# First V unit of the attention layer: PSUM placement, waits and transpose interleaving at the down-projection boundary

A Trainium2 kernel in raw Bass, reviewed for correctness before it was run.

## The reference

~~~python
import jax, jax.numpy as jnp
from jax import lax
import numpy as np
D_MODEL = 1024
BATCH = 1
SEQ = 1024
DEPTH = 2
N_MIXERS = 2
N_LAYERS_A = (DEPTH + 1) // 2
N_LAYERS_B = DEPTH // 2
D_FF = 4 * D_MODEL
EPS = 1e-6
CHUNK = 128
A_WIDTH = 2 * D_MODEL
A_GROUPS = 8
A_GROUP_DIM = A_WIDTH // A_GROUPS
B_HEADS = 16
B_HEAD_DIM = D_MODEL // B_HEADS
Q_BLOCK = 128
kernel_name = "hybrid_gmlp_stickbreaking_trunk"
def rms_norm(x, g):
    xf = x.astype(jnp.float32)
    y = xf * lax.rsqrt(jnp.mean(xf * xf, axis=-1, keepdims=True) + EPS)
    return (y * g.astype(jnp.float32)).astype(x.dtype)
def layer_norm(x, g, b):
    xf = x.astype(jnp.float32)
    mu = jnp.mean(xf, axis=-1, keepdims=True)
    xc = xf - mu
    y = xc * lax.rsqrt(jnp.mean(xc * xc, axis=-1, keepdims=True) + EPS)
    return (y * g.astype(jnp.float32) + b.astype(jnp.float32)).astype(x.dtype)
def chunked_gmlp(x, w_in, v_g, v_b, w_s, b_s, w_out):
    bn, s, _ = x.shape
    z = jax.nn.gelu(x @ w_in, approximate=False)
    u, v = jnp.split(z, 2, axis=-1)
    v = layer_norm(v, v_g, v_b)
    nc = s // CHUNK
    v = v.reshape(bn, nc, CHUNK, A_GROUPS, A_GROUP_DIM)
    causal = jnp.tril(jnp.ones((CHUNK, CHUNK), dtype=bool))
    w_causal = jnp.where(causal[None], w_s, jnp.zeros_like(w_s)).astype(v.dtype)
    mixed = jnp.einsum('gts,bcsgd->bctgd', w_causal, v)
    mixed = mixed + b_s.T.astype(v.dtype)[None, None, :, :, None]
    gated = u * mixed.reshape(bn, s, A_WIDTH)
    return gated @ w_out
def stick_breaking_attention(x, w_qkv, w_out):
    bn, s, _ = x.shape
    qkv = (x @ w_qkv).reshape(bn, s, 3, B_HEADS, B_HEAD_DIM)
    q, k, v = qkv[:, :, 0], qkv[:, :, 1], qkv[:, :, 2]
    scale = B_HEAD_DIM ** -0.5
    outs = []
    for blk in range(s // Q_BLOCK):
        q0 = blk * Q_BLOCK
        kv_len = q0 + Q_BLOCK
        qb = q[:, q0:kv_len]
        kb = k[:, :kv_len]
        vb = v[:, :kv_len]
        z = jnp.einsum('bthd,bshd->bhts', qb, kb).astype(jnp.float32) * scale
        t_pos = q0 + jnp.arange(Q_BLOCK)[:, None]
        s_pos = jnp.arange(kv_len)[None, :]
        causal = s_pos < t_pos
        log_keep = jnp.where(causal, jax.nn.log_sigmoid(-z), 0.0)
        survive = lax.cumsum(log_keep, axis=log_keep.ndim - 1, reverse=True) - log_keep
        log_a = jax.nn.log_sigmoid(z) + survive
        a = jnp.where(causal, jnp.exp(log_a), 0.0)
        outs.append(jnp.einsum('bhts,bshd->bthd', a.astype(vb.dtype), vb))
    o = jnp.concatenate(outs, axis=1).reshape(bn, s, D_MODEL)
    return o @ w_out
def squared_relu_mlp(x, w1, w2):
    return jnp.square(jax.nn.relu(x @ w1)) @ w2
def setup_inputs(seed: int = 0) -> dict:
    key = jax.random.key(seed)
    ks = jax.random.split(key, 16)
    f32 = jnp.float32
    def nrm(k, shape, scale):
        return jax.random.normal(k, shape, f32) * scale
    x = jax.random.normal(ks[0], (BATCH, SEQ, D_MODEL), f32)
    norm_mix_pre = 1.0 + nrm(ks[1], (DEPTH, D_MODEL), 0.02)
    norm_mix_post = 1.0 + nrm(ks[2], (DEPTH, D_MODEL), 0.02)
    norm_ffn_pre = 1.0 + nrm(ks[3], (DEPTH, D_MODEL), 0.02)
    norm_ffn_post = 1.0 + nrm(ks[4], (DEPTH, D_MODEL), 0.02)
    a_w_in = nrm(ks[5], (N_LAYERS_A, D_MODEL, 2 * A_WIDTH), D_MODEL ** -0.5)
    a_v_g = 1.0 + nrm(ks[6], (N_LAYERS_A, A_WIDTH), 0.02)
    a_v_b = nrm(ks[7], (N_LAYERS_A, A_WIDTH), 0.02)
    a_w_s = nrm(ks[8], (N_LAYERS_A, A_GROUPS, CHUNK, CHUNK), CHUNK ** -0.5)
    a_b_s = 1.0 + nrm(ks[9], (N_LAYERS_A, A_GROUPS, CHUNK), 0.01)
    a_w_out = nrm(ks[10], (N_LAYERS_A, A_WIDTH, D_MODEL), A_WIDTH ** -0.5)
    b_w_qkv = nrm(ks[11], (N_LAYERS_B, D_MODEL, 3 * D_MODEL), D_MODEL ** -0.5)
    b_w_out = nrm(ks[12], (N_LAYERS_B, D_MODEL, D_MODEL), D_MODEL ** -0.5)
    mlp_w1 = nrm(ks[13], (DEPTH, D_MODEL, D_FF), D_MODEL ** -0.5)
    mlp_w2 = nrm(ks[14], (DEPTH, D_FF, D_MODEL), D_FF ** -0.5)
    return {"x": x, "norm_mix_pre": norm_mix_pre, "norm_mix_post": norm_mix_post,
            "norm_ffn_pre": norm_ffn_pre, "norm_ffn_post": norm_ffn_post,
            "a_w_in": a_w_in, "a_v_g": a_v_g, "a_v_b": a_v_b, "a_w_s": a_w_s,
            "a_b_s": a_b_s, "a_w_out": a_w_out, "b_w_qkv": b_w_qkv, "b_w_out": b_w_out,
            "mlp_w1": mlp_w1, "mlp_w2": mlp_w2}
def reference(x, norm_mix_pre, norm_mix_post, norm_ffn_pre, norm_ffn_post,
              a_w_in, a_v_g, a_v_b, a_w_s, a_b_s, a_w_out,
              b_w_qkv, b_w_out, mlp_w1, mlp_w2):
    for i in range(DEPTH):
        h = rms_norm(x, norm_mix_pre[i])
        j = i // N_MIXERS
        if i % N_MIXERS == 0:
            m = chunked_gmlp(h, a_w_in[j], a_v_g[j], a_v_b[j], a_w_s[j], a_b_s[j], a_w_out[j])
        else:
            m = stick_breaking_attention(h, b_w_qkv[j], b_w_out[j])
        x = x + rms_norm(m, norm_mix_post[i])
        h = rms_norm(x, norm_ffn_pre[i])
        f = squared_relu_mlp(h, mlp_w1[i], mlp_w2[i])
        x = x + rms_norm(f, norm_ffn_post[i])
    return x
_drawn_inputs = setup_inputs
def setup_inputs(seed=0):
    import zlib
    import numpy as np
    out = dict(_drawn_inputs(seed))
    spreads = {}
    factors = {'norm_mix_post': 2.898,
     'norm_ffn_pre': 3.342,
     'norm_ffn_post': 10.38,
     'a_v_g': 33.901,
     'a_v_b': 33.476,
     'a_b_s': 49.698}
    for name, (base, spread) in spreads.items():
        noise = np.random.default_rng([zlib.crc32(name.encode()), seed]).standard_normal(out[name].shape)
        drawn = base * np.exp(spread * noise) if base else spread * noise
        out[name] = __import__('jax').numpy.asarray(drawn.astype(out[name].dtype))
    for name, factor in factors.items():
        out[name] = (out[name] * factor).astype(out[name].dtype)
    return out
~~~

## The kernel before

This version passed the check below.

Parts that the change does not touch are left out, as marked.

~~~python
from contextlib import ExitStack
import concourse.bass as bass
import concourse.mybir as mybir
from concourse.alu_op_type import AluOpType as ALU
F32, F32R, BF16 = mybir.dt.float32, mybir.dt.float32r, mybir.dt.bfloat16
ACT = mybir.ActivationFunctionType
P = 128
D = 1024
TOK = 1024
NT = TOK // P
KT = D // P
FF = 4 * D
AW = 2 * D
GROUPS = 8
UC = 256
US = KT * UC
HALF = 512
HEADS, HD = 16, 64
EPS = 1e-6
SCALE = HD ** -0.5
MASKED = -1.0e30
PASSES = ((0, 0), (0, 1), (1, 0))
CH_A, CH_M = AW // UC, FF // UC
U_V = 0
U_A = U_V + AW // UC
U_V2 = U_A + 2 * CH_A
U_QK = U_V2 + D // UC
U_O = U_QK + 2 * D // UC
U_END = U_O + D // UC
FI_V = 0
FI_A = FI_V + NT * AW // UC
FI_V2 = FI_A + 4 * CH_A
FI_QK = FI_V2 + NT * D // UC
FI_O = FI_QK + 4 * 2 * D // UC
FI_END = FI_O + NT * D // UC
HB = 2 * NT
BI_SET = 0
BI_A = BI_SET + 4
BI_END = BI_A + 4 * CH_A + 16 * (CH_A - 1)
TAIL = BI_A + 20 * (CH_A - 2) + 8
AI_A = 0
# ... lines 42 to 49 left out
UP = up_order()
UP_N = len(UP)
UP_AT = places(UP)
LEAVE = [x for x in UP[:8] if x != (1, 2)] + [(1, 2)] + UP[8:]
COPY_AT = places([x for x in UP if x[1] in (1, 5, 6)])
SUM_AT = places([x for x in LEAVE if x[1] in (3, 2, 7)])
OUT_AT = places([x for x in LEAVE if x[1] in (3, 2, 7, 4)])
COPY_N, SUM_N, OUT_N = len(COPY_AT), len(SUM_AT), len(OUT_AT)
ASUM_AT = places([(c, s) for c, p in UP if p in (4, 7) for s in ((4,) if p == 4 else (3, 1, 2))])
ASUM_N = len(ASUM_AT)
UP_BANK = {0: dict(A=0, B=1, C=5, D=4), 1: dict(A=6, B=7, C=2, D=3)}
CHAIN = {1: "A", 6: "A", 7: "A", 4: "A", 5: "C", 3: "C", 2: "B"}
W_ORDER = (1, 2, 4, 3)
W_OF = {5: 1, 6: 2, 3: 4, 7: 3}
W_SUM_N = 4 * (CH_M - 1)
SLOT = {2: 0, 3: 1, 1: 2, 7: 3, 4: 4, 5: 5, 6: 6}
HALF_T = NT // 2
QUADS = [(p, t) for t in range(HALF_T) for p in (1, 2)]
QUADS += [(p, i) for i in (0, 1) for p in (5, 6, 3, 7, 4)]
QUADS += [(p, i) for p in (5, 6, 3, 7, 4) for i in (2, 3)]
QUAD_AT = places(QUADS)
QUAD_N = len(QUADS)
# ... lines 72 to 75 left out
KU = 4
UNITS = CH_M // KU
DOWN_P = (1, 5, 6, 3, 2, 7, 4)
STEPS = 7 * UNITS
# ... lines 80 to 85 left out
DOWN = down_order()
DOWN_N = len(DOWN)
DOWN_AT = places(DOWN)
# ... lines 89 to 93 left out
DOWN_FREE = {0: OUT_AT[(CH_M - 2, 4)] + 1, 1: OUT_AT[(CH_M - 2, 2)] + 1, 2: OUT_AT[(CH_M - 1, 3)] + 1,
# ... lines 95 to 124 left out
QP = NT // 2
GH = QP * (QP + 1) // 2
ORDER = (0, 1, 3, 2)
# ... lines 128 to 134 left out
def build(nc, x, g_mix_pre, g_mix_post, g_ffn_pre, g_ffn_post, w_in, v_g, v_b, w_s, b_s, w_aout,
          w_qkv, w_bout, w1, w2, out):
    ctx = ExitStack()
    with ctx:
        def sem(name):
            return ctx.enter_context(nc.semaphore(name))
        place = [-(-nc.sbuf_base // 64) * 64]
        def at(name, shape, dt, offset=None):
            size = 4 if dt != BF16 else 2
            for s in shape[1:]:
# ... lines 145 to 208 left out
        H = [{p: [kb(f"h{layer}_{p}{s}", [P, 4, HALF], F32R, k + 8 * n) for n, s in enumerate(("hi", "lo"))]
              for p, k in zip((1, 5, 6, 3, 2, 7, 4), ks)}
             for layer, ks in enumerate(((168, 0, 16, 32, 48, 96, 112), (168, 0, 16, 32, 96, 48, 112)))]
        W = {p: [kb(f"wu_{p}{s}", [P, 4, P], F32R, 136 + 4 * k + 2 * n) for n, s in enumerate(("hi", "lo"))]
             for k, p in enumerate((1, 2, 5, 6, 3, 7, 4))}
        raw1 = [kb("raw1_0", [P, KT, P], F32, 164), kb("raw1_1", [P, KT, P], F32, 64)]
        S = {1: at("s1", [P, 4, P], F32, o_mix), 2: kb("s2", [P, 4, P], F32, 216), 3: kb("s3", [P, 4, P], F32, 212), 4: kb("s4", [P, 4, P], F32, 214)}
# ... lines 216 to 227 left out
        DOWN_W = {1: blk["11"], 5: blk["t"], 6: blk["11"], 3: blk["22"], 2: blk["21"], 7: blk["12"], 4: blk["t"]}
        psum = ctx.enter_context(nc.psum_tensor("psum", [P, 8, HALF], F32))
        z_ps = [psum[:, 2 * b:2 * b + 2, :].rearrange("p a n -> p (a n)") for b in range(2)]
        xres = [nc.dram_tensor(f"x_res{n}", (TOK, D), F32, kind="Internal").ap() for n in range(3)]
        v_dram = nc.dram_tensor("v_gelu", (AW // UC, P, NT * UC), F32, kind="Internal").ap()
        qk_dram = [nc.dram_tensor(f"qk_{s}", (2 * D, TOK), F32R, kind="Internal").ap() for s in ("hi", "lo")]
        a_dram = nc.dram_tensor("a_forms", (CH_M, P, 7 * HALF), F32, kind="Internal").ap()
        v2_dram = nc.dram_tensor("v_heads", (HEADS // 2, P, NT * 2 * HD), F32, kind="Internal").ap()
# ... lines 236 to 318 left out
        down_psum = sem("down_psum")
        down_acc = sem("down_acc")
        block = ctx.enter_context(nc.Block())
        def cols(w, c):
# ... lines 323 to 357 left out
        def before_up(eng, layer):
            if layer == 0:
                eng.wait_ge(back_psum, BI_END)
            else:
                eng.wait_ge(front_psum, FI_END)
        def part(x, n):
            return x[:, n:n + 1, :].rearrange("p o n -> p (o n)")
        @block.sync
        def _(sp):
# ... lines 367 to 394 left out
            def gmlp_units():
                def up(c):
                    unit(U_A + 2 * c - (0 if isinstance(c, int) and c == 0 else 1), cols(w_in, c), stage_c)
                def load_v(c):
                    wait(sp, vn_lo, c)
                    if isinstance(c, int) and c == 0:
                        for b in range(2):
                            wait(sp, v_out[b], 16 * AW // UC // 2)
                        wait(sp, pre, 2 * NT)
                        wait(sp, hT_psum, HB)
                    sp.dma_start(vst[:].rearrange("p t f -> p (t f)"),
                                 v_dram[bass.ds(c, 1)].rearrange("o p f -> (o p) f")).then_inc(v_in, 16)
# ... lines 407 to 488 left out
            def load_a(layer, n):
                v, p, at_ = n // 7, DOWN_P[n % 7], STEPS * layer + n
                if n < 2:
                    sp.wait_ge(up_psum, up_ready(layer, CH_M - 1, 1))
# ... lines 493 to 499 left out
            def mlp_loads(layer):
                load_up(layer, 2)
                for c in range(1, CH_M):
                    store_a(layer, c - 1, 1) if c == 1 else None
                    if c == 1:
                        store_a(layer, 0, 2)
# ... lines 506 to 520 left out
                store_a(layer, CH_M - 1, 0)
                for n in range(2, STEPS):
                    if n > 2:
                        load_a(layer, n)
                    v, j = n // 7, n % 7
                    if v + 1 < UNITS and j in (3, 4, 5, 6):
                        load_block(layer, v + 1, {3: "11", 4: "22", 5: "21", 6: "12"}[j])
                    if n == STEPS - 4:
                        sp.wait_ge(up_out, OUT_N * (layer + 1))
                        load_g(2 * layer + 2)
# ... lines 531 to 556 left out
            for h in range(2):
                load_qk(h, h)
                load_v(0, h)
            sp.wait_ge(front_psum, FI_O)
            unit(U_O, cols(w_bout, 0), stage_c)
            unit(U_O + 1, cols(w_bout, 1), stage_c)
# ... lines 563 to 584 left out
        def _(pool):
# ... lines 586 to 616 left out
            def w_forms(layer):
# ... lines 618 to 622 left out
                else:
                    pool.wait_ge(down_w_lo, STEPS)
                pool.tensor_tensor(S[1][:], a["12"], a["22"], ALU.add).then_inc(ws_pool, 1)
            def w_forms_rest(b, layer):
# ... lines 627 to 649 left out
            def mlp_boundary(b, layer):
# ... lines 651 to 663 left out
                for c, p in UP[4:]:
                    up_split(layer, c, p)
                for n in range(STEPS - 1):
                    down_w_split(layer, n)
            def down_w_split(layer, n):
                pool.wait_ge(down_w_hi, STEPS * layer + n + 1)
                src, w = early["11"] if n == 0 else DOWN_W[DOWN_P[n % 7]], ring_w[n % 3]
                for k in range(KU):
# ... lines 672 to 675 left out
            add_x(2, 0, 2)
            down_w_split(0, STEPS - 1)
            add_x(2, 2, 4)
            lo(U_V2, 0, wq, stage_q)
            add_x(2, 4)
            lo(U_V2 + 1, 1, wq, stage_q)
            lo_units(U_V2 + 2, U_O, wq, stage_q)
            def stick_mult(k, r):
                _, m, e, tb = tile_of(k)
                c0, c1 = (1 - e) * P, (2 * m + 2) * P
                pool.wait_ge(brk_done, r + k + 1)
                pool.wait_ge(stick_done, r + k + 1)
                pool.tensor_tensor(brk[m][e][:, c0:c1], brk[m][e][:, c0:c1], stick[m][e][:, c0 + 1:c1 + 1],
                                   ALU.mult).then_inc(a_done, 1)
            for k in range(2 * NT):
# ... lines 691 to 699 left out
            add_x(4, 0, 2)
            down_w_split(1, STEPS - 1)
            add_x(4, 2)
        @block.tensor
        def _(pe):
            def t_item(evac, fi, bank, ub, f, half, w=wt, h=hT):
# ... lines 706 to 713 left out
                return mm
            def n_item(evac, fi, bank, ub, t, before=3, c0=0, w=wt, h=hT):
                if before is not None:
                    wait(pe, evac[0], fi - (before + evac[1]))
                n = 0
                for k in range(KT):
                    for sh, sw in PASSES:
                        mm = pe.matmul(psum[:, bank, c0:c0 + UC], h[sh][:, k, t * P:(t + 1) * P],
                                       w[ub][sw][:, k * UC:(k + 1) * UC],
                                       start=(n == 0), stop=(n == 3 * KT - 1))
# ... lines 724 to 733 left out
            def transposes(b, t):
                pe.wait_ge(pre, 2 * (NT * b + t + 1))
                for q in range(2):
                    done = HB * (1 if b else 0) + 2 * t + q - (3 if b else 1)
                    wait(pe, hT_done, done if b == 0 or t > 1 else 0)
                    for j in range(4):
                        k = 4 * q + j
# ... lines 741 to 743 left out
            def quad(b, layer, p, i):
# ... lines 745 to 751 left out
                else:
                    pe.wait_ge(tsum_dve, 8 * layer + 4 * (i - 2) + {5: 1, 6: 2, 7: 3, 4: 4}[p])
                if quad_before(q) is not None:
                    pe.wait_ge(quad_lo, QUAD_N * layer + quad_before(q) + 1)
                src = quad_src(p, i)
# ... lines 757 to 761 left out
            ACT_EV, DVE_EV = (act_evac, 0), (dve_evac, FI_V2)
# ... lines 763 to 766 left out
            for t in range(NT):
                pe.wait_ge(hT_done, 2 * t + 2)
                n_item(ACT_EV, FI_V + t, 4 + t // 2, 0, t, None, (t % 2) * UC).then_inc(front_psum, 1)
                if t + NT // 2 < NT:
                    transposes(0, t + NT // 2)
            ready(U_V + 1)
            for t in range(NT):
                n_item(ACT_EV, FI_V + NT + t, t % 4, 1, t, None if t < 4 else 3).then_inc(front_psum, 1)
                if t == 3:
                    pe.wait_ge(ws_masked, 1)
# ... lines 777 to 787 left out
            def n_units(evac, u0, fi0, i, w=wt, h=hT):
                for b in range(2):
                    ready(i * 2 + (u0 + b))
                    for t in range(NT):
                        n_item(evac, i * (2 * NT) + (fi0 + NT * b + t), t % 4, b, t, 3, 0, w, h).then_inc(front_psum, 1)
            with pe.Fori(1, AW // UC // 2) as i:
                n_units(ACT_EV, U_V, FI_V, i)
            def mixing(c, j):
# ... lines 796 to 800 left out
                for t in range(4 * half, 4 * half + 4):
                    bank, c0 = 4 + 2 * (j % 2) + (t % 4) // 2, (t % 2) * 2 * P
                    for sv in range(2):
                        mm = pe.matmul(psum[:, bank, c0:c0 + 2 * P], vn[sv][:, t, f * P:(f + 1) * P],
                                       wsT[:, bass.ds(c, 1)].rearrange("p g s n -> p (g s n)"),
                                       start=(sv == 0), stop=(sv == 1))
                mm.then_inc(back_psum, 1)
            def up(c, first=False):
                ready(U_A + 2 * c - (0 if first else 1))
                for half in range(2):
                    for f in range(2):
                        j = 2 * half + f
                        wait(pe, ch_lo, c * 4 + (AI_A + j - 3))
                        t_item((act_evac, 0), c * 4 + (FI_A + j), j, 0 if first else 1, f, half).then_inc(front_psum, 1)
                        for item in (((), (), (0, 1), (2, 3)) if first else ((0, 1), (2,), (3,), ()))[j]:
                            mixing(c, item)
# ... lines 817 to 887 left out
                for p, i in QUADS[NT + 10:]:
                    quad(b, layer, p, i)
                for c, p in UP[4:]:
                    if (c, p) == (CH_M - 1, 4):
                        down_product(layer, 0, 0)
                        down_product(layer, 0, 1)
                    if c == 0 and p in (5, 6, 3, 7):
                        pe.wait_ge(quad_lo, QUAD_N * layer + QUAD_AT[(p, 3)] + 1)
                    elif (c, p) == (1, 5):
                        pe.wait_ge(quad_lo, QUAD_N * (layer + 1))
                    up_product(layer, c, p)
            def down_product(layer, n, tp):
                at_ = STEPS * layer + n + 1
                if tp == 0:
                    pe.wait_ge(down_w_lo, at_)
                    pe.wait_ge(down_a_lo, at_)
                before = down_before((n, tp), down_bank)
                if before is not None:
                    pe.wait_ge(down_acc, DOWN_N * layer + before + 1)
                else:
                    pe.wait_ge(up_out, OUT_N * layer + DOWN_FREE[down_bank(n, tp)])
                p = DOWN_P[n % 7]
                m = 0
                for k in range(KU):
                    for sa, sw in PASSES:
                        mm = pe.matmul(psum[:, down_bank(n, tp), :], ring_a[n % 3][sa][:, k, tp * P:(tp + 1) * P],
                                       ring_w[n % 3][sw][:, k, :],
                                       start=(p in (1, 2, 5) and m == 0), stop=(p in (4, 2, 3) and m == 11),
                                       skip_group_check=True)
                        m += 1
                mm.then_inc(down_psum, 1)
            def mlp_down(layer, turn):
                for n, tp in DOWN[2:]:
                    down_product(layer, n, tp)
                    if turn:
                        after = {(STEPS - 2, 1): 0, (STEPS - 1, 1): 1, (STEPS - 2, 3): 2, (STEPS - 1, 3): 3}
                        if (n, tp) in after:
                            t = after[(n, tp)]
                            if t < 2:
                                x = (STEPS - 3, 2 * t + 1)
                                pe.wait_ge(down_acc, DOWN_N * layer + DOWN_AT[x] + 1)
                            transposes(2, t)
            mlp_up(1, 0)
            mlp_down(0, True)
            ready(U_V2)
            pe.wait_ge(down_acc, DOWN_N)
            for t in range(NT):
                pe.wait_ge(hT_done, HB + 2 * (t if t < 4 else NT - 1) + 2)
                n_item(DVE_EV, FI_V2 + t, t % 4, 0, t, None if t < 4 else 3, 0, wq, hT2).then_inc(front_psum, 1)
                if t <= 3:
                    transposes(2, NT - 4 + t)
            ready(U_V2 + 1)
            for t in range(NT):
                n_item(DVE_EV, FI_V2 + NT + t, t % 4, 1, t, 3, 0, wq, hT2).then_inc(front_psum, 1)
            with pe.Fori(1, D // UC // 2) as i:
                n_units(DVE_EV, U_V2, FI_V2, i, wq, hT2)
            with pe.Fori(0, D // UC) as i:
                for b in range(2):
                    ready(i * 2 + (U_QK + b))
                    for j in range(4):
                        t_item(DVE_EV, i * 8 + (FI_QK + 4 * b + j), j, b, j % 2, j // 2, wq, hT2).then_inc(front_psum, 1)
            pe.wait_ge(dve_evac, FI_O - FI_V2)
            def scores(i, k):
                hb, _, zb, tb = tile_of(k)
                if tb == 0:
                    pe.wait_ge(qk_in[hb], (i + k // (2 * NT)) * (6 * 16) + 6 * 16)
                wait(pe, stick_done, i * (2 * NT) + (k - 1))
                s = (tb + 1) * P
                for c0 in range(0, s, HALF):
                    c1 = c0 + max(2 * P, min(HALF, s - c0))
                    for n in range(2):
                        mm = pe.matmul(z_ps[zb][:, c0:c1], q_st[hb][:, tb * P:(tb + 1) * P], k_st[hb][n][:, c0:c1],
                                       start=(n == 0), stop=(n == 1 and c1 < s))
                mm = pe.matmul(z_ps[zb][:, s - P:s], ident_bf[:], mask_bf[:], start=False, stop=True)
                mm.then_inc(z_done, 1)
            def to_keys(i, n, g):
                m, gi = pair(n), groups_before(n) + g
                if g == 0:
                    pe.wait_ge(a_done, i * (2 * NT) + (2 * n + 2))
                wait(pe, aT_in, i * (2 * GH) + (gi - 1))
                for p in (2 * g, 2 * g + 1):
                    for e in range(2):
                        if p == 0 and e == 0:
                            continue
                        col = (1 - e) * P + (2 * m + 1 - p) * P
                        at_col = (p % 2) * 2 * P + e * P
                        mm = pe.transpose(psum[:, 4 + gi % 2, at_col:at_col + P], brk[m][e][:, col:col + P], ident[:])
                mm.then_inc(aT_psum, 1)
            def values(i, n, g):
                m, hb = pair(n), (n // QP) % 2
                if g == 0 and n % QP == 0:
                    pe.wait_ge(vh_in[hb], i * 16 + 16)
                if g == 0 and n % 2 == 0:
                    wait(pe, o_split, i * 4 + (n // 2 - 1))
                pe.wait_ge(aT_in, i * (2 * GH) + (groups_before(n) + g + 1))
                for p in (2 * g, 2 * g + 1):
# ... lines 984 to 1014 left out
            for u in range(D // UC):
                ready(U_O + u)
                last = u == D // UC - 1
                for t in range(NT):
                    before = 3 if not last or t < 2 else 1
                    n_item(DVE_EV, FI_O + u * NT + t, t % (2 if last else 4), u % 2, t, before).then_inc(front_psum, 1)
                    if last and 3 <= t <= 6:
                        if t == 3:
                            pe.wait_ge(dve_evac, FI_END - NT - FI_V2)
                        quad(3, 1, 1, t - 3)
                        quad(3, 1, 2, t - 3)
            pe.wait_ge(dve_evac, FI_END - FI_V2)
            mlp_up(3, 1)
            mlp_down(1, False)
        @block.scalar
        def _(act):
# ... lines 1031 to 1033 left out
            def square_m(b, t):
                n = NT * (b - 1) + t
                if b == 3:
                    act.wait_ge(dve_evac, FI_END - FI_V2 - NT + t + 1)
                elif b == 1:
                    act.wait_ge(back_evac, TAIL + 2 * t + 2)
                else:
                    act.wait_ge(down_acc, DOWN_N * (b // 2 - 1) + finishes(t)[-1] + 1)
                wait(act, m_sq, n)
                act.wait_ge(x_sq, NT * b + max(0, t - 1) if b < 4 else NT * 4)
# ... lines 1044 to 1058 left out
            def take_hi(b, t):
                for q in range(2):
                    act.wait_ge(hT_psum, HB * (1 if b else 0) + 2 * t + q + 1)
                    act.activation((hT2 if b else hT)[0][:, 4 * q:4 * q + 4, t * P:(t + 1) * P],
                                   psum[:, hT_bank(b, t) + q, :].rearrange("p (k n) -> p k n", k=4),
                                   ACT.Copy).then_inc(front_hi, 1)
# ... lines 1065 to 1077 left out
            def boundary(b):
                for t in range(NT):
                    if t == 2:
                        down_take_w(b // 2 - 1, STEPS - 1)
                        down_take_a(b // 2 - 1, STEPS - 1)
                    square_m(b, t)
                    if b < 4:
# ... lines 1085 to 1088 left out
                        if t == 3:
                            act.wait_ge(down_a_lo, STEPS)
                            hi(U_V2, 0, wq, stage_q)
                if b < 4:
                    square_x(b, NT - 1)
                    for t in range(NT - 3, NT):
                        take_hi(b, t)
                    act.wait_ge(down_psum, DOWN_N)
                    hi(U_V2 + 1, 1, wq, stage_q)
            def boundary_up(b, layer):
                for t in range(NT):
                    if b == 3 and t == 0:
                        act.wait_ge(front_psum, FI_O + 3 * NT)
                        up_take(layer, 0, 1)
                        up_take(layer, 0, 2)
# ... lines 1104 to 1143 left out
            def down_slot_free(layer, n, ups):
                if n >= 3:
                    act.wait_ge(down_psum, DOWN_N * layer + max(DOWN_AT[(n - 3, tp)] for tp in range(HALF_T)) + 1)
                else:
                    act.wait_ge(up_psum, max(up_ready(layer, CH_M - 1, x) for x in ups))
            def down_take_a(layer, n):
                down_slot_free(layer, n, ((6,), (2, 7), (4,))[min(n, 2)])
                act.wait_ge(a_in[n % 2], 16 * (layer * (STEPS // 2) + n // 2 + 1))
                act.activation(ring_a[n % 3][0][:], a_raw[n % 2][:], ACT.Copy).then_inc(down_a_hi, 1)
            def down_take_w(layer, n):
# ... lines 1154 to 1164 left out
            def mlp(b, layer):
                taken = 8
                for c, p in LEAVE:
# ... lines 1168 to 1181 left out
                    if (c, p) == (CH_M - 1, 7):
                        down_take_a(layer, 1)
                for n in range(2, STEPS - 1):
                    down_take(layer, n)
            act.wait_ge(eps_set, 1)
# ... lines 1187 to 1197 left out
            for t in range(NT):
                act.wait_ge(front_psum, FI_V + t + (2 if t % 2 == 0 else 1))
                act.activation(vring[:, 0, t, :], psum[:, 4 + t // 2, (t % 2) * UC:(t % 2 + 1) * UC],
                               ACT.Gelu).then_inc(act_evac, 1)
# ... lines 1202 to 1204 left out
            for t in range(NT):
                act.wait_ge(front_psum, FI_V + NT + t + 1)
                act.activation(vring[:, 1, t, :], psum[:, t % 4, 0:UC], ACT.Gelu).then_inc(act_evac, 1)
                if t == 3:
# ... lines 1209 to 1215 left out
            def v_units(i, last=False):
                for b in range(2):
                    act.wait_ge(v_out[b], i * 16)
                    act.wait_ge(v_stats, i * (2 * NT) + (b - 1) * NT)
                    for t in range(NT):
                        act.wait_ge(front_psum, i * (2 * NT) + (FI_V + b * NT + t + 1))
                        act.activation(vring[:, b, t, :], psum[:, t % 4, 0:UC], ACT.Gelu).then_inc(act_evac, 1)
                    if not (last and b):
# ... lines 1224 to 1232 left out
            def gate_chunk(c, ab):
# ... lines 1234 to 1240 left out
                def gelu(j):
                    act.wait_ge(front_psum, c * 4 + (FI_A + j + 1))
                    act.activation(ut[:, j, :], psum[:, j, :], ACT.Gelu).then_inc(act_evac, 1)
                def gated_hi(j):
# ... lines 1245 to 1254 left out
                if last:
                    act.wait_ge(front_psum, FI_A + 4 * CH_A)
                    hi(c * 2 + (U_A + 1), 1)
                gelu(3)
# ... lines 1259 to 1272 left out
            for u in range(D // UC):
                b = u % 2
                act.wait_ge(front_psum, FI_V2 + (u + 1) * NT)
                hi(U_V2 + u + 2, b, wq, stage_q)
                act.wait_ge(dve_evac, (u + 1) * NT)
                for j in range(2):
                    act.dma_start(v2_dram[2 * u + j], v2ring[b][:, j].rearrange("p t s d -> p (t s d)")).then_inc(v2_out[b], 16)
            def qk_step(i, last=False):
                for b in range(2):
                    if not (isinstance(i, int) and i == 0):
                        act.wait_ge(qk_out[b], i * 32)
                    for j in range(4):
                        act.wait_ge(front_psum, i * 8 + (FI_QK + 4 * b + j + 1))
                        act.activation(a_buf[b][0][:, j % 2, (j // 2) * HALF:(j // 2 + 1) * HALF], psum[:, j, :],
                                       ACT.Copy).then_inc(front_hi, 1)
                    if not last:
                        hi(i * 2 + (U_QK + b + 2), b, wq, stage_q)
                    act.wait_ge(dve_evac, i * 8 + (FI_QK - FI_V2 + 4 * b + 4))
                    for s in range(2):
                        act.dma_start(qk_dram[s].rearrange("(u p) n -> p u n", p=P)[:, bass.ds(4 * i + 2 * b, 2), :].bitcast(F32),
# ... lines 1293 to 1310 left out
            def keys_in(i, n, g):
                gi, c0 = groups_before(n) + g, P if g == 0 else 0
                act.wait_ge(aT_psum, i * (2 * GH) + (gi + 1))
                wait(act, av_done, i * (2 * GH) + groups_before(n - 1))
                act.activation(aT[n % 2][:, g * HALF + c0:(g + 1) * HALF], psum[:, 4 + gi % 2, c0:HALF],
                               ACT.Copy).then_inc(aT_in, 1)
            def out_hi(i, r):
# ... lines 1318 to 1322 left out
            def att_step(i):
# ... lines 1324 to 1329 left out
                for n in range(2 * QP):
                    out = None if n % 2 == 0 or (first and n == 1) else (i, n // 2 - 1) if n > 1 else (i - 1, 3)
                    for g in range(4):
                        if not (last and n >= 2 * QP - 2):
# ... lines 1334 to 1342 left out
            for u in range(2, D // UC):
                act.wait_ge(front_psum, FI_O + (u - 1) * NT)
                hi(U_O + u, u % 2)
            boundary_up(3, 1)
# ... lines 1347 to 1349 left out
        def _(dve):
# ... lines 1351 to 1375 left out
            def take_lo(b, t):
                for q in range(2):
                    hi_count[0] += 1
                    dve.wait_ge(front_hi, hi_count[0])
                    dst = slice(t * P, (t + 1) * P)
                    h = hT2 if b else hT
                    dve.tensor_tensor(h[1][:, 4 * q:4 * q + 4, dst], psum[:, hT_bank(b, t) + q, :].rearrange("p (k n) -> p k n", k=4),
                                      h[0][:, 4 * q:4 * q + 4, dst].bitcast(F32), ALU.subtract).then_inc(hT_done, 1)
            def quad_split(layer, p, i):
                q = QUAD_AT[(p, i)]
                dst = (slice(None), slice(None), slice(i * P, (i + 1) * P))
                dve.wait_ge(quad_hi, QUAD_N * layer + q + 1)
                dve.tensor_tensor(H[layer][p][1][dst], psum[:, quad_bank(q), :].rearrange("p (k n) -> p k n", k=4),
# ... lines 1389 to 1484 left out
            def gate_chunk(c, ab):
# ... lines 1486 to 1490 left out
                def gated_lo(j):
                    dve.wait_ge(ch_hi, c * 4 + (j + 1))
                    dst = (slice(None), j % 2, slice((j // 2) * HALF, (j // 2 + 1) * HALF))
                    dve.tensor_tensor(a_buf[ab][1][dst], psum[:, j, :], a_buf[ab][0][dst].bitcast(F32),
                                      ALU.subtract).then_inc(ch_lo, 1)
# ... lines 1496 to 1609 left out
            def down_split(layer, n, k):
                dve.wait_ge(down_a_hi, STEPS * layer + n + 1)
                ins = dve.tensor_tensor(ring_a[n % 3][1][:, k, :], a_raw[n % 2][:, k, :], ring_a[n % 3][0][:, k, :].bitcast(F32),
                                        ALU.subtract)
                if k == KU - 1:
                    ins.then_inc(down_a_lo, 1)
            def down_add(layer, n, tp):
                t, half = down_dst(n, tp)
                dst = h_piece(t, half)
                src = psum[:, down_bank(n, tp), :]
                dve.wait_ge(down_psum, DOWN_N * layer + DOWN_AT[(n, tp)] + 1)
                before = down_before((n, tp), down_dst)
                if before is None:
                    if n == 1:
                        dve.wait_ge(t_sum, 4 * UNITS * layer + 3)
                    dve.tensor_copy(dst, src).then_inc(down_acc, 1)
                else:
                    dve.wait_ge(down_acc, DOWN_N * layer + before + 1)
                    dve.tensor_tensor(dst, src, dst, ALU.add).then_inc(down_acc, 1)
            def mlp(b, layer):
                for c, p in LEAVE:
# ... lines 1631 to 1642 left out
                        a_form(layer, c, 3)
                    if p in (3, 2, 7, 4):
                        up_square_out(layer, b, c, p)
                    if p == 7:
                        a_form(layer, c, 1)
                        a_form(layer, c, 2)
                    if p == 4:
                        a_form(layer, c, 4)
                    if (c, p) == (CH_M - 1, 5):
                        block_form(layer, 0, 1)
                    if (c, p) == (CH_M - 1, 6):
                        for k in range(KU):
                            down_split(layer, 0, k)
                    if (c, p) == (CH_M - 1, 7):
                        for k in range(KU):
                            down_split(layer, 1, k)
                        block_form(layer, 0, 2)
                for n in range(STEPS - 4):
                    v, j = n // 7, n % 7
                    if j in (0, 1):
                        block_form(layer, v, 3 + j)
                    elif j in (5, 6) and v + 1 < UNITS:
                        block_form(layer, v + 1, j - 4)
                    for tp in range(HALF_T):
                        down_add(layer, n, tp)
                        if n + 2 < STEPS:
                            down_split(layer, n + 2, tp)
                for k in range(KU):
                    down_split(layer, STEPS - 2, k)
            def finish_down(layer):
                def finish(t):
                    for k in finishes(t):
                        down_add(layer, *DOWN[k])
                    if t == 2:
                        for k in range(KU):
                            down_split(layer, STEPS - 1, k)
                return finish
            mlp(1, 0)
            boundary(2, finish_down(0))
            for u in range(D // UC):
                b = u % 2
                if u >= 2:
                    dve.wait_ge(v2_out[b], 32 * (u // 2))
                for t in range(NT):
                    dve.wait_ge(front_psum, FI_V2 + u * NT + t + 1)
                    dve.tensor_copy(v2ring[b][:, :, t, :, :],
                                    psum[:, t % 4, 0:UC].rearrange("p (h s d) -> p h s d", h=2, s=2)).then_inc(dve_evac, 1)
            with dve.Fori(0, D // UC) as i:
                for b in range(2):
                    for j in range(4):
                        dst = (slice(None), j % 2, slice((j // 2) * HALF, (j // 2 + 1) * HALF))
                        dve.wait_ge(front_hi, i * 8 + (hi_count[0] + 4 * b + j + 1))
                        ins = dve.tensor_tensor(a_buf[b][1][dst], psum[:, j, :], a_buf[b][0][dst].bitcast(F32), ALU.subtract)
                        ins.then_inc(dve_evac, 1)
            hi_count[0] += 4 * 2 * D // UC
            dve.wait_ge(x_out, 16 * NT * 2)
            for b in range(2):
                dve.memset(aT[b][:, 0:P], 0.0).then_inc(rows_set, 1)
            def ones_column(m):
                for e in range(2):
                    dve.memset(stick[m][e][:, (2 * m + 2) * P:(2 * m + 2) * P + 1], 1.0).then_inc(rows_set, 1)
            dve.wait_ge(qk_out[0], 32 * (2 * D // UC) // 2)
            for m in range(QP - 1):
                ones_column(m)
            dve.wait_ge(rows_set, 2 + 2 * (QP - 1))
            def sticks(i, k):
                _, m, e, tb = tile_of(k)
                dve.wait_ge(keep_done, i * (2 * NT) + (k + 1))
                wait(dve, a_done, i * (2 * NT) + (k - NT + 1))
                row = stick[m][e][:, (1 - e) * P:(2 * m + 2) * P][:, ::-1]
                unused = brk[m][e][:, (1 - e) * P:(2 * m + 2) * P]
                keep = z_ps[e][:, 0:(tb + 1) * P][:, ::-1]
                dve.tensor_tensor_scan(row, keep, unused, 1.0, ALU.mult, ALU.bypass).then_inc(stick_done, 1)
            def out_lo(i, r):
                h2, g = r // 2, r % 2
                half = slice(h2 * HD, (h2 + 1) * HD)
                dve.wait_ge(o_hi, i * 4 + (r + 1))
                dst = (half, bass.ds(i, 1), slice(g * HALF, (g + 1) * HALF))
                dve.tensor_tensor(hT[1][dst], psum[half, 6 + g:7 + g, :], hT[0][dst].bitcast(F32),
                                  ALU.subtract).then_inc(o_split, 1)
            def att_step(i):
                first, last = isinstance(i, int) and i == 0, isinstance(i, int) and i == HEADS // 2 - 1
                if first:
                    for k in range(4):
                        sticks(0, k)
                    dve.wait_ge(qk_out[1], 32 * (2 * D // UC) // 2)
                    ones_column(QP - 1)
                    dve.wait_ge(rows_set, 2 + 2 * QP)
                for n in range(2 * QP):
                    more = not (last and n >= 2 * QP - 2)
                    out = None if n % 2 == 0 or (first and n == 1) else (i, n // 2 - 1) if n > 1 else (i - 1, 3)
                    for g in range(4):
                        if more and g % 2 == 0:
# ... lines 1736 to 1740 left out
            def o_part(u, t):
                bank = t % (4 if u < D // UC - 1 else 2)
                dve.wait_ge(front_psum, FI_O + u * NT + t + 1)
                if u == 0 and t == 0:
                    dve.wait_ge(av_done, GH * HEADS)
                return dve.tensor_copy(acc[:, t, u * UC:(u + 1) * UC], psum[:, bank, 0:UC])
            for u in range(D // UC - 1):
                for t in range(NT):
                    o_part(u, t).then_inc(dve_evac, 1)
            def o_finish(t):
                o_part(D // UC - 1, t).then_inc(dve_evac, 1)
            boundary_up(3, 1, o_finish)
            mlp(3, 1)
            boundary(4, finish_down(1))
INPUTS = ["x", "norm_mix_pre", "norm_mix_post", "norm_ffn_pre", "norm_ffn_post", "a_w_in", "a_v_g", "a_v_b",
          "a_w_s", "a_b_s", "a_w_out", "b_w_qkv", "b_w_out", "mlp_w1", "mlp_w2"]
def kernel(**inputs):
# ... lines 1758 to 1762 left out
    for name in INPUTS:
        a = np.ascontiguousarray(inputs[name])
        arrays[name + "_in"] = a
        ap[name] = nc.dram_tensor(name + "_in", a.shape, F32, kind="ExternalInput").ap()
    y = nc.dram_tensor("y_out", (TOK, D), F32, kind="ExternalOutput").ap()
# ... lines 1768 to 1773 left out
~~~

## The change

The change starts the attention layer's V projection earlier, while the MLP boundary before it is still finishing. Each of the first four token tiles waits only for the down-projection product that last used its PSUM bank, instead of for all of them. The eight tiles of unit `U_V2` are packed two to a bank in banks 0–3, in columns 0:256 and 256:512, so no tile waits for an evacuation. Transposes 4–7 are respread between the tiles, and the Vector engine's copy for unit 0 reads the matching column half.

~~~diff
--- before.py
+++ after.py
@@ -929,14 +929,15 @@
                             transposes(2, t)
             mlp_up(1, 0)
             mlp_down(0, True)
             ready(U_V2)
-            pe.wait_ge(down_acc, DOWN_N)
             for t in range(NT):
-                pe.wait_ge(hT_done, HB + 2 * (t if t < 4 else NT - 1) + 2)
-                n_item(DVE_EV, FI_V2 + t, t % 4, 0, t, None if t < 4 else 3, 0, wq, hT2).then_inc(front_psum, 1)
-                if t <= 3:
-                    transposes(2, NT - 4 + t)
+                if t < HALF_T:
+                    pe.wait_ge(down_acc, DOWN_AT[(STEPS - 1, t)] + 1)
+                pe.wait_ge(hT_done, HB + 2 * t + 2)
+                n_item(DVE_EV, FI_V2 + t, t % 4, 0, t, None, t // 4 * UC, wq, hT2).then_inc(front_psum, 1)
+                if t in (0, 1, 3, 4):
+                    transposes(2, {0: 4, 1: 5, 3: 6, 4: 7}[t])
             ready(U_V2 + 1)
             for t in range(NT):
                 n_item(DVE_EV, FI_V2 + NT + t, t % 4, 1, t, 3, 0, wq, hT2).then_inc(front_psum, 1)
             with pe.Fori(1, D // UC // 2) as i:
@@ -1684,10 +1685,11 @@
                 if u >= 2:
                     dve.wait_ge(v2_out[b], 32 * (u // 2))
                 for t in range(NT):
                     dve.wait_ge(front_psum, FI_V2 + u * NT + t + 1)
+                    c0 = t // 4 * UC if u == 0 else 0
                     dve.tensor_copy(v2ring[b][:, :, t, :, :],
-                                    psum[:, t % 4, 0:UC].rearrange("p (h s d) -> p h s d", h=2, s=2)).then_inc(dve_evac, 1)
+                                    psum[:, t % 4, c0:c0 + UC].rearrange("p (h s d) -> p h s d", h=2, s=2)).then_inc(dve_evac, 1)
             with dve.Fori(0, D // UC) as i:
                 for b in range(2):
                     for j in range(4):
                         dst = (slice(None), j % 2, slice((j // 2) * HALF, (j // 2 + 1) * HALF))
~~~

## The check

The check is the build for the chip, then a run in the instruction-level simulator with its race detector on. The run must end, and the outputs must be finite and agree with the reference within bounds. The ways it can end:

A. it passes
B. a data race: two accesses to the same memory (SBUF, PSUM or DRAM) that nothing orders, a PSUM bank conflict among them
C. a semaphore race: a wait that different increments can meet, or an increment or clear that is not ordered with a wait and can change what the wait sees
D. deadlock or hang: instructions wait on each other for ever, whether the build finds the cycle, the simulator stops, or the run times out
E. NaN or inf turns up in an output or on the way
F. wrong values: finite, but they differ from the reference by more than the check allows
G. a read of memory that was never written or still holds another tile's data, or an access out of bounds
H. the build refuses the kernel: no space, an operand or instruction that the hardware rules do not allow, or a check of the builder such as low-precision accumulation
I. the chip stops the program with an error

## The review, before the run

Constants: HB = 16 and FI_V2 = 64 + 32 = 96. Item t of unit 0 raises `front_psum` to 97 + t. The new PE order is items 0, T4, 1, T5, 2, 3, T6, 4, T7, 5, 6, 7, where Tn is `transposes(2, n)`.

**PSUM banks 0–3, PE against DVE (least trusted).** Items t and t+4 now share bank t. The new `n_item(..., t % 4, 0, t, None, t // 4 * UC, ...)` waits for no evacuation. The reader still waits only `dve.wait_ge(front_psum, FI_V2 + u * NT + t + 1)`, its own item. What orders the read of columns 0:256 against the write of columns 256:512 in the same bank?

- Bank 0: DVE reaches the copies only after `boundary(2, ...)`, which ends with the lo split of tile 7. That split needs ACT's `take_hi(2, 7)`, which needs T7, and PE issues T7 after item 4. So copy 0 follows item 4 and is safe.
- Bank 1: item 5 follows T7 and waits `hT_done` ≥ 28, which T7's own second wait (16 + 15 - 3 = 28) already met. Copy 1 waits `front_psum` ≥ 98, while item 5's completion makes it 102. Neither side waits for the other.
- Bank 2: copy 2 waits for 99 and item 6 makes 103. Unordered.
- Bank 3: copy 3 waits for 100. Item 7 waits `hT_done` ≥ 32, which DVE posts just before it begins the copies. Unordered.

They also overlap in time. An item is 24 matmuls of 256 columns, about 2.6 µs warm. A copy is about 0.4 µs. Let tile 7's split end at T; copies 1, 2 and 3 then run from roughly T+0.4 to T+1.6. Item 7 cannot start before T. Whether PE is in item 5, in item 6 or waiting at item 7 at T, at least one copy lands inside an item writing its bank.

The columns are disjoint, but the Trainium skill's PSUM page says a TensorE write and a VectorE read of one bank and quadrant at the same time collide even on disjoint columns. All 128 partitions are used on both sides.

The first V unit also packs two items per bank, but its ACT reader waits `FI_V + t + (2 if t % 2 == 0 else 1)`, so both halves are complete before either is read. The new DVE copy has no such term; it would need `FI_V2 + t + 5` for t < 4. The old code was safe because item 4 waited for `dve_evac` ≥ 1 and unit 0 used one item per bank at a time.

**Bank reuse by unit 1.** Item t waits `dve_evac` ≥ 8 + t - 3 = t + 5. For t = 0..3 this covers both copies of that bank. Safe.

**Down-projection to item t.** Steps 26 and 27 (p = 7, 4) are on chain A. With A in banks 0–3, `DOWN_AT[(STEPS - 1, t)] + 1` is the last read of bank t. The mapping function is not shown. However, the old interleave of items in banks 0–3 with four-deep transposes implies that the transposes use banks 4–7. Probably safe.

**Transposes.** Their order is still 4, 5, 6, 7, so `hT_psum` and `front_hi` counts hold. Each waits for its bank's previous lo split. Safe.

**Deadlock.** T6 needs tile 4's split, which needs T4. T7 needs tile 5's split, which needs T5. Item 3 needs the last down add, which the old code reached before T4. No cycle.

**hT2 reads.** `HB + 2 * t + 2` covers both splits of tile t, and item 7 waits for 32, so unit 1 sees all tiles. Safe.

**Semaphores.** `front_psum`, `dve_evac`, `down_acc` and `hT_done` keep a single raising engine and the same totals here. Safe.

**Shapes and numerics.** `c0 + UC` is at most 512, and writer and reader use the same `t // 4 * UC`. `start=True` on the second half clears bits, not data, after the first half's sum is complete. Safe.

A 8%, B 84%, C 1%, D 2%, E 1%, F 2%, G 1%, H 0.5%, I 0.5%.

Forecast: B.

## The result

The version failed with a data race.

~~~text
PsumBankConflict: PSUM bank conflict (core 0): DVE READ(psum) and the earlier PE WRITE(psum) both use PSUM bank 1, partitions 0-31, and nothing orders them: the earlier instruction is PE instruction #6412 and engine DVE is only synchronized with PE instructions through #6388. Two engines may not access one 2048-byte PSUM bank within the same 32-partition quadrant at the same time, reads included and whether or not their bytes overlap (here partitions 0-127 on PE and 0-127 on DVE): the bank is one single-ported RAM per partition and the hardware does not arbitrate. On trn2 the NEFF runs to completion and NRT reports TRAINIUM_NC_ERROR_TYPE_PSUM_COLLISION (NRT_EXEC_COMPLETED_WITH_ERR, code 1004), a colliding read can return corrupted data and a colliding Activation or DVE write is mostly dropped; measured for every pairing of a PE write, an Activation read or write and a DVE read or write in one block, clean across quadrants and across banks. Order the two with a semaphore wait, or put them on different banks. (neuron-cc's scheduler fences such pairs, in a pass concourse does not run; Tile serializes the accesses to each PSUM bank.)
Prior Instruction I-8352 :  PE Matmult out=[dt.float32@psum_set+768:[[4096, 128], [1, 256]]] in=[dt.float32r@wq0_hi_126_set+1792:[[2048, 128], [1, 256]], dt.float32r@hT2_lo_124_set+7808:[[8192, 128], [1, 128]]] start_tensor_calc=False stop_tensor_calc=True tile_size=(128, 128) tile_position=(0, 0)  update:S[front_psum]++1
Current Instruction I-20428 : DVE TensorCopy wait:S[front_psum]>=98 out=[dt.float32@v2ring0_62_set+128:[[2048, 128], [1024, 2], [1, 128]]] in=[dt.float32@psum_set+512:[[4096, 128], [1, 256]]]  update:S[dve_evac]++1
~~~

## The repair

A later version passed the same check. Against the failing version:

~~~diff
--- before.py
+++ after.py
@@ -1681,18 +1681,20 @@
             mlp(1, 0)
             boundary(2, finish_down(0))
             for u in range(D // UC):
                 b = u % 2
                 if u >= 2:
                     dve.wait_ge(v2_out[b], 32 * (u // 2))
                 for t in range(NT):
                     dve.wait_ge(front_psum, FI_V2 + u * NT + t + 1)
                     c0 = t // 4 * UC if u == 0 else 0
+                    if u == 0 and t < HALF_T:
+                        dve.wait_ge(front_psum, FI_V2 + t + HALF_T + 1)
                     dve.tensor_copy(v2ring[b][:, :, t, :, :],
                                     psum[:, t % 4, c0:c0 + UC].rearrange("p (h s d) -> p h s d", h=2, s=2)).then_inc(dve_evac, 1)
             with dve.Fori(0, D // UC) as i:
                 for b in range(2):
                     for j in range(4):
                         dst = (slice(None), j % 2, slice((j // 2) * HALF, (j // 2 + 1) * HALF))
                         dve.wait_ge(front_hi, i * 8 + (hi_count[0] + 4 * b + j + 1))
                         ins = dve.tensor_tensor(a_buf[b][1][dst], psum[:, j, :], a_buf[b][0][dst].bitcast(F32), ALU.subtract)
                         ins.then_inc(dve_evac, 1)
~~~

## Why

**The lines.** The change packs items t and t+4 of unit `U_V2` into bank t. Item t writes columns 0:256 and item t+4 writes columns 256:512, through `n_item(DVE_EV, FI_V2 + t, t % 4, 0, t, None, t // 4 * UC, wq, hT2)`. The old argument was `None if t < 4 else 3`. It made item 4 wait for `dve_evac` ≥ 100 - (3 + 96) = 1, so the copy out of a bank came before the next write into it. With `None` that wait is gone, and the Vector engine got nothing in its place. Its copy still waits only `dve.wait_ge(front_psum, FI_V2 + u * NT + t + 1)`.

**The arithmetic of the message.** FI_V2 is 64 + 32 = 96, and item t raises `front_psum` to 97 + t.

- The reader waits `S[front_psum]>=98`, which is copy t = 1 of unit 0. Its source `psum_set+512` is bank 1, columns 0:256.
- The writer's output is `psum_set+768`, which is bank 1, columns 256:512. Its stationary operand starts at `hT2_lo_124_set+7808`, and 7808 = 7·1024 + 5·128, so k = 7 and t = 5. It has `stop_tensor_calc=True`, so it is the last matmul of item 5.
- Item 5 raises the count to 102. A wait for 98 covers item 1 and says nothing of item 5.

The two writes do not share a byte with each other's reader. The rule is per bank and 32-partition quadrant, and both sides use partitions 0-127.

**Why bank 1 and not bank 0.** The message says DVE is synchronized with PE through #6388 and the conflicting matmul is #6412. The gap of 24 equals one item's matmuls (8 values of k times 3 passes). This fits the order 4, T7, 5: DVE is ordered after `transposes(2, 7)` through the hi and lo splits of tile 7, and so after item 4. The numbering rule for PE instructions is not shown, so this is a close fit rather than proof. Copies 2 and 3 against items 6 and 7 have the same missing order by the code, but the run stopped before reporting on them.

**The repair.** The added lines `if u == 0 and t < HALF_T:` and `dve.wait_ge(front_psum, FI_V2 + t + HALF_T + 1)` remove the fault. For t = 0..3 the waits are 101 to 104, which are the completions of items 4 to 7. Each copy of a first half now starts after the second half of its bank is finished. The copies for t = 4..7 wait for their own items, which are already the second halves.

The next writer of bank t is item t of unit 1. It waits `dve_evac` ≥ t + 5, so both copies of that bank are done by then. This is a cure: no PE write of units 0 and 1 into banks 0–3 can now run beside a unit 0 copy from the same bank. It makes no cycle, because items 4 to 7 wait for no evacuation and the `hT_done` counts they wait for are raised before the copies begin, and the later version passed. The wait for t = 0 appears redundant, given the order through T7.

**Lines with no part in it.** The repair leaves the per-tile `down_acc` waits, the lowered `hT_done` waits, the new order of transposes 4 to 7 and the column choice `c0` as they were, and that version passed. The failing run itself was never compared for values.

**Not settled.** The runs do not show whether PE and DVE would touch bank 1 in the same cycle on a chip, nor how much of the earlier start the added waits give back.

## On a chip

Yes, if the accesses overlap in time: the Trainium skill's page "PSUM — Partial Sum Buffer" reports that a TensorE write and a VectorE read on one bank and quadrant raise `PSUM_COLLISION` (status 1004) even at disjoint columns, and that colliding reads mostly return wrong data. Here that could corrupt V values copied into `v2ring`. The tool message gives the same rule and says that a colliding read can return corrupted data; this kernel was not run on a chip.

## The review in hindsight

The review forecast B and named the pair that the tool reported: copy 1, waiting for 98, against item 5, which raises the count to 102. The deciding step was to ask, bank by bank, what orders the read of the first half against the write of the second, without being reassured by disjoint columns. It then compared the new reader with the first V unit, whose ACT reader carries the extra term `(2 if t % 2 == 0 else 1)`, and saw that the DVE copy had no such term.

Its finding that bank 0 is ordered through T7 agrees with the message, which passes over bank 0 and reports bank 1. The fix it suggested, waiting for `FI_V2 + t + 5` for t < 4, is the wait that the repair adds.

One claim went further than the evidence: "at least one copy lands inside an item writing its bank" rests on estimated durations, and no run shows times. The forecast did not need it, because the message objects to the missing order.

## What to carry to other kernels

When two results are packed into disjoint columns of one PSUM bank, on the same quadrants, to avoid waiting for an evacuation, the read of the first must be ordered after the write of the second, because a bank collides by bank and quadrant and not by address. Removing a writer's wait for its reader takes away an order, so look for what replaces it: for example the reader's wait for the later write, a chain through other instructions, or a move of the write to another bank, whose own accesses then need the same check. Check each bank separately, since an order that happens to come through another chain, as for bank 0 here, need not hold for its neighbours.
